# A change to a kernel

A Trainium2 kernel in Tile for eight cores. Each change is traced through the code before it is run; then its result is given, and at the end why.

## The inputs

From the reference program:

~~~python
D_MODEL = 2048
BATCH = 1
SEQ = 512
DEPTH = 1
D_MIX = D_MODEL
D_LRU = D_MIX // 2
D_RWKV = D_MIX - D_LRU
LRU_HEADS = 4
LRU_HEAD_DIM = D_LRU // LRU_HEADS
CONV_WIDTH = 4
LRU_C = 8.0
RWKV_HEAD_DIM = 64
RWKV_HEADS = D_RWKV // RWKV_HEAD_DIM
W_LORA = 64
A_LORA = 64
G_LORA = 160
RWKV_PROJ_W = 3 * D_RWKV + W_LORA + A_LORA + G_LORA
IN_W = 2 * D_LRU + RWKV_PROJ_W
D_FF = -(-8 * D_MODEL // (3 * 256)) * 256
N_MOD = 6
RMS_EPS = 1e-6
GN_EPS = 64e-5
L2_EPS = 1e-12
kernel_name = "hybrid_rglru_rwkv7_adaln_layer"
_IN_SPLITS = [D_LRU, 2 * D_LRU]
_RWKV_SPLITS = [int(s) for s in np.cumsum([D_RWKV, D_RWKV, D_RWKV, W_LORA, A_LORA])]
_first_inputs = setup_float32
~~~

## The kernel

This version passes the check below. Parts that the changes do not touch are left out, as marked.

~~~python
import concourse.bass as bass
from concourse import mybir
BF = mybir.dt.bfloat16
F32 = mybir.dt.float32
ACT = mybir.ActivationFunctionType
OP = mybir.AluOpType
AX = mybir.AxisListType
R8 = ("core_a", "core_b", "hbm")
GRP = [list(range(8))]
P = 128
T = 512
EXPM = -0.6065306597126334
# ... lines 13 to 26 left out
def bc(ap, shape):
    return ap.broadcast_to(shape)
def kernel(tc, ins, outs):
    nc = tc.nc
    v, s, g, pe, sy = nc.vector, nc.scalar, nc.gpsimd, nc.tensor, nc.sync
    ds = bass.ds
# ... lines 33 to 36 left out
    ):
# ... lines 38 to 41 left out
        def B(i, shape=None, dt=F32):
            cnt[0] += 1
            return psp.tile(shape or [P, 512], dt, name=f"b{i}_{cnt[0]}", offset=i * 2 * K)
        def L(shape, dt, name, off):
            return big.tile(shape, dt, name=name, offset=int(off * K))
        xnA = L([P, 8, 16, 64], BF, "xnA", 0)
# ... lines 48 to 51 left out
        xs = L([P, 16, 64], BF, "xs", 43)
        hT = L([P, 16, 514], BF, "hT", 48)
        wlo = L([P, 16, 288], BF, "wlo", 64.5)
        wk = L([P, 16, P], BF, "wk", 73.5)
        wr = L([P, 16, P], BF, "wr", 77.5)
        wv = L([P, 16, P], BF, "wv", 81.5)
        wlru = L([P, 16, P], BF, "wlru", 85.5)
        wgt = L([P, 16, P], BF, "wgt", 89.5)
        ya = L([P, 8, T], BF, "ya", 94)
        yb = L([P, 8, T], BF, "yb", 102)
        u_all = L([P, 8, T], BF, "u_all", 110)
        wout = L([P, 16, 256], BF, "wout", 118)
        lo_all = L([P, 3, 8, 64], BF, "lo_all", 126)
# ... lines 65 to 67 left out
        bdb = cst.tile([P, P], BF, name="bdb")
        cent = cst.tile([P, P], BF, name="cent")
# ... lines 70 to 80 left out
        pid = nc.partition_id()
# ... lines 82 to 85 left out
        def ld(dst, src, after=(), depth=3):
            i = sy.dma_start(out=dst, in_=src)
            for a_ in after:
                tc.add_manual_dep(raw(i), iname(a_), DEP, reason="order")
            if len(lds) >= depth:
                tc.add_manual_dep(raw(i), iname(lds[-depth]), DEP, reason="throttle")
            lds.append(i)
            return i
        def ldt(dst, src, **kw):
            return sy.dma_start(out=dst, in_=src)
        tokt = cst.tile([1, 16], F32, name="tokt")
        ntok = [0]
        def token():
            i = g.memset(tokt[:, ntok[0]:ntok[0] + 1], 0.0)
            ntok[0] += 1
            return i
# ... lines 102 to 107 left out
        wada = ins["w_ada"][0].rearrange("(p k) (m c) -> p k m c", k=16, m=6)
# ... lines 109 to 112 left out
        xin = ins["x"][0].rearrange("(a p) f -> p a f", p=P)
# ... lines 114 to 118 left out
        for i, n in enumerate(("rwkv_k_k", "rwkv_k_a", "rwkv_w0", "rwkv_a0")):
            g.dma_start(out=row2[6 + i:7 + i], in_=ins[n][0:1])
        g.dma_start(out=row2[10:14], in_=ins["conv_w"][0])
        win = ins["w_in"][0].rearrange("(k p) c -> p k c", p=P)
        def wload(w_, o_, after=(), n=2):
            e_ = 16 // n
            for q in range(n):
                ld(w_[:, q * e_:(q + 1) * e_], win[:, q * e_:(q + 1) * e_, ds(pid * P + o_, P)], after)
        w2p = cst.tile([P, P], BF, name="w2p")
        a2p = cst.tile([P, P], BF, name="a2p")
        g2a = cst.tile([P, P], BF, name="g2a")
        g2b = cst.tile([P, P], BF, name="g2b")
        row3 = cst.tile([7, P], BF, name="row3")
        wa_ = cst.tile([P, 2, P], BF, name="wa_")
        wx_ = cst.tile([P, 2, P], BF, name="wx_")
        xown = cst.tile([P, 4, 256], BF, name="xown")
        fgb = cst.tile([P, 256], BF, name="fgb")
        gfb = cst.tile([P, 256], BF, name="gfb_b")
        v.memset(w2p[64:128], 0.0)
        v.memset(a2p[0:64], 0.0)
        v.memset(g2b[0:96], 0.0)
        v.tensor_copy(idb[:], idf[:])
        v.tensor_scalar(nidb[:], idf[:], -1.0, None, OP.mult)
        v.memset(bdb[:], 0.0)
        v.memset(bdb[0:64, 0:64], 1.0)
        v.memset(bdb[64:128, 64:128], 1.0)
        v.tensor_scalar(bd64[:], bdb[:], 1.0 / 64, None, OP.mult)
        v.tensor_tensor(cent[:], idb[:], bd64[:], OP.subtract)
        mAK = cst.tile([P, 2, 64], BF, name="mAK")
        mAB = cst.tile([P, 2, 64], BF, name="mAB")
        mPN = cst.tile([P, 64], BF, name="mPN")
        id2 = cst.tile([P, 64], BF, name="id2")
        for a in range(2):
            h_ = slice(64 * a, 64 * a + 64)
            v.tensor_copy(mAK[h_], mk2[h_, :, h_])
            v.tensor_scalar(mAB[h_], mk2[h_, :, h_], -1.0, None, OP.mult)
            v.tensor_scalar(mPN[h_], mkn[h_, h_], -1.0, None, OP.mult)
            v.tensor_copy(id2[h_], idb[h_, h_])
# ... lines 157 to 159 left out
        v.memset(gne[:], 64e-5)
        v.memset(rme[:], 1e-6)
        nhf = cst.tile([P, 1], F32, name="nhf")
        v.memset(nhf[:], -0.5)
# ... lines 164 to 170 stand in the diff
            inc = cx.remote_dma_broadcast_einops(dst, src, remote_sem=sm, repeat=pat)
# ... lines 172 to 177 stand in the diff
        v.scalar_tensor_tensor(junk[:, 1152:2048], xo[:, 1152:2048], 1.0, xo[:, 1152:2048], OP.mult, OP.mult, accum_out=ssq[:, 1:2])
        v.tensor_tensor(rsx[:], ssq[:, 0:1], ssq[:, 1:2], OP.add)
        v.tensor_scalar(rsx[:], rsx[:], 1.0 / 2048, 1e-6, OP.mult, OP.add)
        g.tensor_tensor(rsx[:], rsx[:], nhf[0:64], OP.pow)
        v.tensor_scalar(xo[:], xo[:], rsx[:], None, OP.mult)
        pxt = B(0, [P, 16, 64], BF)
        for k in range(16):
# ... lines 185 to 191 stand in the diff
        pe.matmul(pr1[:, 12:16], lhsT=nrow[:], rhs=idb[0:4, 0:4], start=True, stop=True)
        col1 = cst.tile([P, 16], F32, name="col1")
        v.tensor_copy(col1[:], pr1[:, 0:16])
        bada = col1[:, 0:12].rearrange("p (t m) -> p m t", t=2)
        gmx, gfn = col1[:, 12:14], col1[:, 14:16]
        pa = B(7)
# ... lines 198 to 201 left out
                              start=k == 0, stop=k == 15)
        mod4 = cst.tile([P, 2, 2], F32, name="mod4")
        v.tensor_tensor(mod4[:], pa[:, 0:4].rearrange("p (m t) -> p m t", m=2), bada[:, 0:2], OP.add)
# ... lines 205 to 215 stand in the diff
            G_ = gsa[:, k // 2, 0, k % 2:k % 2 + 1]
            S_ = gsa[:, k // 2, 1, k % 2:k % 2 + 1]
            o_ = hT[:, k, 2:514].rearrange("p (r t) -> p r t", r=8)
            if k % 3 < 2:
                v.tensor_scalar(o_, xnA[:, :, k], G_, S_, OP.mult, OP.add)
            else:
                s.activation(o_, xnA[:, :, k], ACT.Identity, bias=S_, scale=G_)
        wa2 = L([P, 16, 4, 256], BF, "wa2", 0)
        rec_cm = tc.sbuf_pool(name="rec", bufs=1)
        rec = rec_cm.__enter__()
        def h1(n):
            return rec.tile([P, T], BF, tag="h1", bufs=10, name=n)
        def R_(shape, dt, n):
            return rec.tile(shape, dt, name=n)
        def l2(n):
            return rec.tile([P, T], F32, tag="l2", bufs=5, name=n)
        prf = cst.tile([P, 24], F32, name="prf")
        pr2 = B(6)
        pe.matmul(pr2[:, 0:14], lhsT=row2[:], rhs=idb[0:14, 0:14], start=True, stop=True)
        v.tensor_copy(prf[:, 0:14], pr2[:, 0:14])
        omu = cst.tile([P, 6], F32, name="omu")
        v.tensor_scalar(omu[:], prf[:, 0:6], -1.0, 1.0, OP.mult, OP.add)
        ka1 = cst.tile([P, 1], F32, name="ka1")
        v.tensor_scalar(ka1[:], prf[:, 7:8], -1.0, 1.0, OP.mult, OP.add)
        def pc(i):
            return prf[:, i:i + 1]
        MU, KK, KA, W0, A0, CW, CB, BA, BX, LAM, LNG, LNB, RKP = 0, 6, 7, 8, 9, 10, 14, 15, 16, 17, 18, 19, 20
# ... lines 243 to 250 stand in the diff
            v.scalar_tensor_tensor(out[:, 1:T], src[:, 0:T - 1], pc(MU + i), tmp[:, 1:T], OP.mult, OP.add)
        mixA = L([P, T], F32, "mixA", 35)
        mixB = L([P, T], F32, "mixB", 37)
        rn = L([P, T], F32, "rn", 39)
        sw = L([P, T], F32, "sw", 41)
        Gp = L([P, T], F32, "Gp", 43)
# ... lines 257 to 298 stand in the diff
        v.tensor_scalar(kkr[:], km[:], pc(KK), None, OP.mult)
# ... lines 300 to 318 stand in the diff
        s.activation(E3p[:, :, 1:65], Gp[:].rearrange("p (c t) -> p c t", t=64), ACT.Exp, scale=EXPM)
        s.activation(E2[:], Gp[:], ACT.Exp, scale=-EXPM)
# ... lines 321 to 412 stand in the diff
                    o_ = slice((h * 4 + j) * 64, (h * 4 + j) * 64 + 64)
                    for a in range(2):
                        pe.matmul(pPn[hsl[a], o_], lhsT=PT[hsl[a], h, j], rhs=PN[hsl[a], h, j], start=True, stop=True)
            if pPt is not None:
                for h in range(2):
                    for j in range(4):
                        o_ = slice((h * 4 + j) * 64, (h * 4 + j) * 64 + 64)
                        for a in range(2):
                            pe.matmul(pPt[hsl[a], o_], lhsT=PN[hsl[a], h, j], rhs=PT[hsl[a], h, j], start=True, stop=True)
            nPN = rot("PN")
            v.tensor_copy(nPN[:].rearrange("p h j t -> p (h j t)"), pPn[:])
            PN = nPN
            if pPt is not None:
                nPT = rot("PT")
                s.copy(nPT[:].rearrange("p h j t -> p (h j t)"), pPt[:])
                PT = nPT
            for h in range(2):
                for j in range(4):
                    o_ = slice((h * 4 + j) * 64, (h * 4 + j) * 64 + 64)
                    for a in range(2):
                        pe.matmul(pTT[hsl[a], o_], lhsT=PN[hsl[a], h, j], rhs=TTb[hsl[a], h, j], start=False, stop=True,
                                  skip_group_check=True)
# ... lines 435 to 476 stand in the diff
                for a in range(2):
                    pe.matmul(pX[hsl[a], j, h], lhsT=TTb[hsl[a], h, j], rhs=RA[hsl[a], j, h].rearrange("p w x -> p (w x)"),
                              start=True, stop=True)
# ... lines 480 to 492 stand in the diff
                    bk, kk_ = btok[hsl[a], j, hsl[h]], ktok[hsl[a], j, hsl[h]]
                    vv = vt[hsl[a], j, hsl[h]]
# ... lines 495 to 511 stand in the diff
        Sb = rec.tile([P, 64], BF, tag="Sb", bufs=8, name="Sb")
        v.tensor_copy(Sb[:], NDc[:, 0])
        DD = cst.tile([P, 8], F32, name="DD")
        v.tensor_tensor(DD[:, 0:7], eG[:, 0:7], eG[:, 1:8], OP.mult)
        def ft(n):
            return rec.tile([P, 64], F32, tag=n, bufs=2, name=n)
        qD = ft("qD")
# ... lines 519 to 525 stand in the diff
            Sbs.append(Sb)
            if c < 6:
                ee = ft("ee")
                v.scalar_tensor_tensor(ee[:], qD[:], eG[:, c + 1:c + 2], NDc[:, c + 1], OP.mult, OP.add)
            v.scalar_tensor_tensor(Sb[:], pS[:, 0:64], eG[:, c:c + 1], qD[:], OP.mult, OP.add)
# ... lines 531 to 541 stand in the diff
            for j in range(4):
# ... lines 543 to 551 stand in the diff
        fsc = cst.tile([P, 1], F32, name="fsc")
        def ystate(cs_):
            for c in cs_:
                a, j = c % 2, c // 2
                for h in range(2):
                    i_ = pe.matmul(pY[hsl[h], a, j * 64:j * 64 + 64], lhsT=Sbs[c][hsl[h]], rhs=RTc[hsl[h], c], start=False,
                                   stop=True, skip_group_check=True)
                    tc.add_manual_dep(raw(i_), iname(fence[0]), DEP, reason="row tiles share a bank")
        def gn(hf):
            hs = slice(hf * 256, hf * 256 + 256)
# ... lines 562 to 629 stand in the diff
            for t in range(2):
                for k in range(16):
                    pe.matmul(pm[:, m * 2 + t:m * 2 + t + 1], lhsT=wa2[:, k, m, t * P:(t + 1) * P], rhs=cs[:, k:k + 1],
                              start=k == 0, stop=k == 15)
        mod6 = cst.tile([P, 3, 2], F32, name="mod6")
        v.tensor_tensor(mod6[:], pm[:, 0:6].rearrange("p (m t) -> p m t", m=3), bada[:, 2:5], OP.add)
        shf = cst.tile([P, 2], BF, name="shf")
# ... lines 637 to 646 stand in the diff
        guin = ins["w_gu"][0].rearrange("(k p) c -> p k c", p=P)
        def gload(dst, o_, n):
            for q in range(2):
                src = guin[:, 8 * q:8 * q + 8, ds(pid * 704 + o_, n)]
                ld(dst[:, 8 * q:8 * q + 8], src if n <= P else src.rearrange("p k (m c) -> p k m c", c=P))
# ... lines 652 to 660 left out
        ld(wa2[:, :, 3], wada[:, :, 5, ds(pid * 256, 256)])
# ... lines 662 to 664 left out
        x2T = L([P, 2, T], F32, "x2T", 110)
        zz = L([P, 2, T], BF, "zz", 114)
        sqz = L([P, 2, T], BF, "sqz", 116)
        rsb = L([P, T], F32, "rsb", 126)
        ssg = cst.tile([8, T], F32, name="ssg")
        ssl = cst.tile([1, T], F32, name="ssl")
# ... lines 671 to 683 stand in the diff
        v.tensor_copy(z_all[:, :, :, 1], shfa[:])
        toks = []
        for hf in range(2):
            hs = slice(hf * 256, hf * 256 + 256)
            for t in range(2):
                for k in range(8):
                    pe.matmul(po[t][:, hs], lhsT=wout[:, 8 + k, t * P:(t + 1) * P], rhs=yb[:, k, hs], start=False, stop=k == 7,
                              skip_group_check=True)
                v.scalar_tensor_tensor(x2T[:, t, hs], po[t][:, hs], mod6[:, 0, t:t + 1], xoT[:, t, hs], OP.mult, OP.add)
                s.activation(sqz[:, t, hs], x2T[:, t, hs], ACT.Square)
                v.tensor_scalar(zz[:, t, hs], x2T[:, t, hs], Gf[:, t:t + 1], None, OP.mult)
            bcast(cc, z_all[:, :, :, 2 + hf * 256:258 + hf * 256], zz[:, :, hs], "R p t s -> S p R t s", sem[hf])
            toks.append(token())
            pss = B(5)
            for t in range(2):
                pe.matmul(pss[:, 0:256], lhsT=onb[:], rhs=sqz[:, t, hs], start=t == 0, stop=t == 1)
# ... lines 700 to 706 stand in the diff
        v.tensor_tensor(gfc[:], pgf[:, 0:256], gfb[:], OP.add)
        wd = L([P, 8, 5, 256], BF, "wd", 0)
        wdh = L([P, 4, 256], BF, "wdh", 20)
        x2k = L([P, 4, 256], F32, "x2k", 22)
        wdin = ins["w_down"][0].rearrange("(r q) f -> r q f", r=8)
        wdp = wdin.rearrange("(a b) q f -> b q a f", b=2)
        for b in range(2):
            ld(wdh[64 * b:64 * b + 64], wdp[b, 640:704])
        for r in range(8):
            ld(wd[:, r], wdin[r, 0:640].rearrange("(i p) f -> p i f", p=P))
# ... lines 717 to 719 left out
        act_all = ffn.tile([P, 8, 5, T], BF, name="act_all")
        act_h = ffn.tile([P, 9, T], BF, name="act_h")
        ca = tc.collective(replica_groups=GRP, shared_outs=[act_all[:], act_h[:]], sems=2)
        cc = ca.__enter__()
        sem = list(cc.sems)
# ... lines 725 to 729 left out
        def rstd(h2):
            hs2 = slice(h2 * 256, h2 * 256 + 256)
            prs = B(h2)
            pe.matmul(prs[:, 0:256], lhsT=onf[0:8], rhs=ssg[0:8, hs2], start=True, stop=True)
            s.preload_act_table_set("natural_log_exp_and_others")
            s.activation(rsb[:, hs2], prs[:, 0:256], ACT.Ln, scale=1.0 / 2048, bias=rme[:])
            s.activation(rsb[:, hs2], rsb[:, hs2], ACT.Exp, scale=-0.5)
        def gu(m, hf, bk):
            p_ = B(bk)
            r_ = slice(1, 258) if hf == 0 else slice(258, 514)
            n = 257 if hf == 0 else 256
            for k in range(16):
                pe.matmul(p_[:, 0:n], lhsT=gw(m, k), rhs=z_all[:, k // 2, k % 2, r_], start=k == 0, stop=k == 15)
            if hf == 0:
                s.copy(shb[:, m:m + 1], p_[:, 0:1])
                return p_[:, 1:257]
            return p_[:, 0:256]
        for hf in range(2):
            hs = slice(hf * 256, hf * 256 + 256)
            inc = 0
            for i in range(6):
# ... lines 751 to 772 left out
                if i == 0:
# ... lines 774 to 777 left out
                    for b in range(2):
                        inc += cc.remote_dma_broadcast_einops(act_h[64 * b:64 * b + 64, 1 - b:9 - b, hs], ac[0:64],
                                                              remote_sem=sem[hf], repeat="R p t -> S p R t")
                else:
                    v.tensor_tensor(tu[:], up_, rsb[:, hs], OP.mult)
                    v.scalar_tensor_tensor(ac[:], tu[:], ub_, sg[:], OP.add, OP.mult)
                    inc += cc.remote_dma_broadcast_einops(act_all[:, :, i - 1, hs], ac[:], remote_sem=sem[hf],
                                                          repeat="R p t -> S p R t")
            cc.wait_inc(sem[hf], inc, acquire=[act_all[:, :, :, hs], act_h[:, :, hs]])
# ... lines 787 to 794 left out
        cf = tc.collective(replica_groups=GRP, shared_outs=[x3_all[:]], sems=4)
        cc = cf.__enter__()
        sem = list(cc.sems)
# ... lines 798 to 802 left out
        for q in range(4):
# ... lines 804 to 819 left out
            bcast(cc, x3_all[:, q], pay[:], "R p f -> S p R f", sem[q])
# ... lines 821 to 825 left out
            for b in range(2):
                bs = slice(4 * b, 4 * b + 4)
                src = x3_all[:, q, bs, 0:128].bitcast(BF)
# ... lines 829 to 836 left out
~~~

## The check

Each version is built for the chip and then run in the instruction-level simulator with its race detector on. The run must end, and the outputs must be finite and agree with the reference within bounds. A version can fail by a data race, a semaphore race, a deadlock, NaN or inf, wrong values, a read of memory that it has not written, or a refusal by the build. The simulator fills memory that was never written with NaN and refuses most reads of bytes that still belong to an earlier tile. Tile gives a tile its slot at its first write; tiles of one tag take their slots in the order in which the code first writes them, while other ready work may be reordered; a deadlock over slots is found when the kernel is built.

## Change 1, to the kernel above

~~~diff
--- before.py
+++ after.py
@@ -164,7 +164,7 @@
         gsa = cst.tile([P, 8, 2, 2], F32, name="gsa")
         shfa = cst.tile([P, 8, 2], BF, name="shfa")
         lo_s = cst.tile([P, 3, 64], BF, name="lo_s")
-        cc1 = tc.collective(replica_groups=GRP, shared_outs=[xnA[:], gsa[:], lo_all[:], u_all[:], ya[:], shfa[:], yb[:]], sems=8)
+        cc1 = tc.collective(replica_groups=GRP, shared_outs=[xnA[:], gsa[:], lo_all[:], u_all[:], ya[:], shfa[:], yb[:]], sems=9)
         cc = cc1.__enter__()
         sem = list(cc.sems)
         def bcast(cx, dst, src, pat, sm):
@@ -172,6 +172,7 @@
             cx.wait_inc(sm, inc, acquire=[dst])
         cs = cst.tile([P, 16], BF, name="cs")
         s.activation(cs[:], cT[:], ACT.Silu)
+        s.preload_act_table_set("sigmoid_and_others")
         ssq = cst.tile([64, 2], F32, name="ssq")
         rsx = cst.tile([64, 1], F32, name="rsx")
         s.activation(junk[:, 0:1152], xo[:, 0:1152], ACT.Square, accum_out=ssq[:, 0:1])
@@ -185,7 +186,7 @@
             pe.transpose(pxt[:, k], xo[:, k * P:(k + 1) * P], idb[0:64, 0:64])
         v.tensor_copy(xs[:, 0:8], pxt[:, 0:8])
         s.copy(xs[:, 8:16], pxt[:, 8:16])
-        bcast(cc, xnA[:], xs[:], "R p k t -> S p R k t", sem[5])
+        xinc = [cc.remote_dma_broadcast_einops(xnA[:, :, 0:8], xs[:, 0:8], remote_sem=sem[5], repeat="R p k t -> S p R k t")]
         pr1 = B(6)
         for t in range(2):
             pe.matmul(pr1[:, t * 6:t * 6 + 6], lhsT=brow[:, t * P:(t + 1) * P], rhs=idb[0:6, 0:6], start=True, stop=True)
@@ -205,11 +206,15 @@
         gs = cst.tile([P, 2, 2], F32, name="gs")
         v.scalar_tensor_tensor(gs[:, 0], mod4[:, 1], 1.0, gmx, OP.add, OP.mult)
         v.tensor_copy(gs[:, 1], mod4[:, 0])
-        bcast(cc, gsa[:], gs[:], "R p m t -> S p R m t", sem[0])
+        ginc = cc.remote_dma_broadcast_einops(gsa[:], gs[:], remote_sem=sem[0], repeat="R p m t -> S p R m t")
+        xinc.append(cc.remote_dma_broadcast_einops(xnA[:, :, 8:16], xs[:, 8:16], remote_sem=sem[8], repeat="R p k t -> S p R k t"))
         t0 = token()
-        wload(wk, 3072, (t0,))
+        cc.wait_inc(sem[5], xinc[0], acquire=[xnA[:, :, 0:8]])
+        cc.wait_inc(sem[0], ginc, acquire=[gsa[:]])
+        cc.wait_inc(sem[8], xinc[1], acquire=[xnA[:, :, 8:16]])
         for q in range(2):
-            ld(wlo[:, 8 * q:8 * q + 8], win[:, 8 * q:8 * q + 8, 5120:5408])
+            ld(wlo[:, 8 * q:8 * q + 8], win[:, 8 * q:8 * q + 8, 5120:5408], (t0,))
+        wload(wk, 3072)
         ldt(w2p[0:64], ins["rwkv_w2"][0])
         ldt(a2p[64:128], ins["rwkv_a2"][0], depth=4)
         for k in range(16):
@@ -243,8 +248,6 @@
         def proj(w_, p_, ks):
             for k in ks:
                 pe.matmul(p_[:], lhsT=w_[:, k], rhs=hT[:, k, 2:514], start=k == 0, stop=k == 15)
-        pk = B(1)
-        proj(wk, pk, range(16))
         def mix(src, i, out, tmp):
             s.activation(tmp[:], src[:], ACT.Identity, scale=omu[:, i:i + 1])
             v.tensor_copy(out[:, 0:1], tmp[:, 0:1])
@@ -257,42 +260,40 @@
         cm = L([P, T], BF, "cm", 45)
         v.memset(cm[:], 1.0)
         v.memset(cm[:].rearrange("p (c t) -> p c t", t=64)[:, :, 0:1], 0.0)
+        E3p = R_([P, 8, 66], BF, "E3p")
+        v.memset(E3p[:, :, 0:1], 1.0)
         v.tensor_copy(hown[:], hT[:, :, ds(pid * 64 + 1, 65)])
         plo = B(0)
+        plo3 = plo[:, 0:195].rearrange("p (i t) -> p i t", i=3)
         for i, o_ in enumerate((0, 128, 160)):
             for k in range(16):
                 pe.matmul(plo[:, i * 65:i * 65 + 65], lhsT=wlo[:, k, o_:o_ + P], rhs=hown[:, k], start=k == 0, stop=k == 15)
-        lm = cst.tile([P, 3, 64], F32, name="lm")
-        for i in range(3):
-            s.activation(lm[:, i], plo[:, i * 65 + 1:i * 65 + 65], ACT.Identity, scale=omu[:, 3 + i:4 + i])
-            v.scalar_tensor_tensor(lm[:, i], plo[:, i * 65:i * 65 + 64], pc(MU + 3 + i), lm[:, i], OP.mult, OP.add)
+        lm = L([P, 3, 64], F32, "lm", 37)
+        lm2 = L([P, 3, 64], F32, "lm2", 38)
+        v.tensor_tensor(lm[:], plo3[:, :, 1:65], bc(omu[:, 3:6].unsqueeze(2), [P, 3, 64]), OP.mult)
+        v.tensor_tensor(lm2[:], plo3[:, :, 0:64], bc(prf[:, 3:6].unsqueeze(2), [P, 3, 64]), OP.mult)
+        v.tensor_tensor(lm[:], lm[:], lm2[:], OP.add)
+        s.activation(lo_s[0:64, 0], lm[0:64, 0], ACT.Tanh)
         s.activation(lo_s[:, 1:3], lm[:, 1:3], ACT.Sigmoid)
-        s.activation(lo_s[0:64, 0], lm[0:64, 0], ACT.Tanh)
         v.tensor_copy(lo_s[64:128, 0], lm[64:128, 0])
         bcast(cc, lo_all[:], lo_s[:], "R p a t -> S p a R t", sem[1])
         t1k = token()
-        wload(wr, 2048)
+        pk = B(1)
+        proj(wk, pk, range(16))
+        for q in range(2):
+            ld(wv[:, 8 * q:8 * q + 8], win[:, 8 * q:8 * q + 8, ds(pid * P + 4096, P)], (t1k,) if q else ())
         ldt(g2a[:], ins["rwkv_g2"][0][0:128], depth=4)
         ldt(g2b[96:128], ins["rwkv_g2"][0][128:160], depth=5)
-        for q in range(2):
-            ld(wv[:, 8 * q:8 * q + 8], win[:, 8 * q:8 * q + 8, ds(pid * P + 4096, P)], (t1k,) if q else ())
         wload(wlru, 0)
         for i, n in enumerate(("conv_b", "lru_ba", "lru_bx", "lru_lambda")):
             ldt(row3[i:i + 1], ins[n][0:1], depth=4 + i)
-        wload(wgt, 1024)
         ldt(row3[4:5], ins["rwkv_ln_g"][0:1], depth=4)
         ldt(row3[5:6], ins["rwkv_ln_b"][0:1], depth=4)
         ldt(row3[6:7], ins["rwkv_r_k"][0].rearrange("h k -> (h k)").unsqueeze(0), depth=4)
+        wload(wr, 2048)
+        wload(wgt, 1024)
         ldt(wa_[:], ins["lru_wa"][0, 0].rearrange("(k p) c -> p k c", p=P), depth=4)
         ldt(wx_[:], ins["lru_wx"][0, 0].rearrange("(k p) c -> p k c", p=P), depth=4)
-        for q in range(2):
-            ld(wout[:, 8 * q:8 * q + 8], ins["w_out"][0].rearrange("(k p) c -> p k c", p=P)[:, 8 * q:8 * q + 8])
-        for m in range(3):
-            for q in range(2):
-                ld(wa2[:, 8 * q:8 * q + 8, m], wada[:, 8 * q:8 * q + 8, 2 + m, ds(pid * 256, 256)])
-        ld(xown[:], xin[:, :, ds(pid * 256, 256)])
-        ldt(fgb[:], ins["final_norm_g"].rearrange("(o f) -> o f", o=1).broadcast_to([P, 256]), depth=4)
-        ldt(gfb[:], ins["b_ada"][0:1, ds(pid * 256 + 5 * 2048, 256)].broadcast_to([P, 256]), depth=4)
         km = h1("km")
         mix(pk, 1, km, mixA)
         kkr = L([P, T], BF, "kkr", 46)
@@ -300,19 +301,17 @@
         sq = L([P, T], BF, "sq", 47)
         v.tensor_tensor(sq[:], kkr[:], kkr[:], OP.mult)
         lo_f = [lo_all[:, i].rearrange("p r t -> p (r t)") for i in range(3)]
-        E3p = R_([P, 8, 66], BF, "E3p")
-        v.memset(E3p[:, :, 0:1], 1.0)
         pw, pav = B(2), B(3)
         pe.matmul(pw[:], lhsT=w2p[:], rhs=lo_f[0], start=True, stop=True)
         pe.matmul(pav[:], lhsT=a2p[:], rhs=lo_f[0], start=True, stop=True)
         s.activation(sw[:], pw[:], ACT.Sigmoid, bias=pc(W0))
         av = h1("av")
         s.activation(av[:], pav[:], ACT.Sigmoid, bias=pc(A0))
+        s.preload_act_table_set("natural_log_exp_and_others")
         v.tensor_tensor_scan(Gp[:], cm[:], sw[:], 0.0, OP.mult, OP.add)
         psq = B(5)
         pe.matmul(psq[:], lhsT=bdb[:], rhs=sq[:], start=True, stop=True)
         v.tensor_scalar(rn[:], psq[:], 1e-24, None, OP.max)
-        s.preload_act_table_set("natural_log_exp_and_others")
         s.activation(rn[:], rn[:], ACT.Ln)
         s.activation(rn[:], rn[:], ACT.Exp, scale=-0.5)
         E2 = h1("E2")
@@ -321,92 +320,91 @@
         eG = R_([P, 8], F32, "eG")
         s.activation(eG[:], Gp[:].rearrange("p (c t) -> p c t", t=64)[:, :, 63], ACT.Exp, scale=EXPM)
         c8 = lambda t_: t_[:].rearrange("p (c t) -> p c t", t=64)
-        pr = B(4)
-        proj(wr, pr, range(16))
-        pg = B(6)
-        pe.matmul(pg[:], lhsT=g2a[:], rhs=lo_f[1], start=True, stop=False)
-        pe.matmul(pg[:], lhsT=g2b[:], rhs=lo_f[2], start=False, stop=True)
         al = h1("al")
         v.tensor_tensor(al[:], kkr[:], rn[:], OP.mult)
         ar = R_([P, 2, 8, 64], BF, "ar")
-        v.tensor_tensor(ar[:, 0], c8(al), E3p[:, :, 0:64], OP.mult)
         bh = h1("bh")
         v.tensor_tensor(bh[:], al[:], av[:], OP.mult)
+        v.tensor_tensor(ar[:, 0], c8(al), E3p[:, :, 0:64], OP.mult)
         v.tensor_tensor(bh[:], bh[:], E2[:], OP.mult)
-        rm = h1("rm")
-        mix(pr, 0, rm, mixB)
-        v.tensor_tensor(ar[:, 1], c8(rm), E3p[:, :, 1:65], OP.mult)
+        kp = h1("kp")
+        kh = h1("kh")
+        g.tensor_scalar(kp[:], av[:], pc(KA), ka1[:], OP.mult, OP.add)
+        g.tensor_tensor(kp[:], kp[:], km[:], OP.mult)
+        v.tensor_tensor(kh[:], kp[:], E2[:], OP.mult)
+        def low(n):
+            return tc.high_priority(offset=-n)
+        vm = R_([P, T], BF, "vm")
+        pv = B(4)
+        proj(wv, pv, range(16))
+        mix(pv, 2, vm, mixA)
+        pg = B(6)
         gT = R_([P, T], BF, "gT")
+        with low(100):
+            pe.matmul(pg[:], lhsT=g2a[:], rhs=lo_f[1], start=True, stop=False)
+            pe.matmul(pg[:], lhsT=g2b[:], rhs=lo_f[2], start=False, stop=True)
         s.copy(gT[:], pg[:])
-        AB = R_([P, 2, 4, 2, 64], BF, "AB")
-        AK = R_([P, 2, 4, 2, 64], BF, "AK")
+        AB1 = R_([P, 2, 4, 64], BF, "AB1")
+        AK = R_([P, 2, 2, 4, 64], BF, "AK")
         def rot(n):
             return rec.tile([P, 2, 4, 64], BF, tag=n, bufs=2, name=n)
         def tsl(c):
             return slice(c * 64, c * 64 + 64)
-        def low(n):
-            return tc.high_priority(offset=-n)
         hsl = [slice(0, 64), slice(64, 128)]
-        pAB = B(2, [P, 2, 4, 128])
-        pPN = B(0, [P, 2, 512])
-        PN = rot("PN")
-        for j in range(4):
-            for a in range(2):
-                c = 2 * j + a
-                for h in range(2):
-                    pe.matmul(pAB[hsl[a], h, j].rearrange("p (w t) -> p w t", w=2), lhsT=bh[hsl[h], tsl(c)], rhs=ar[hsl[h], :, c],
-                              start=True, stop=True)
-                    pe.matmul(pPN[hsl[a], h, j * 64:j * 64 + 64], lhsT=ar[hsl[h], 0, c], rhs=bh[hsl[h], tsl(c)], start=True, stop=True)
-        for h in range(2):
-            v.tensor_tensor(AB[:, h].rearrange("p j w t -> p j (w t)"), pAB[:, h],
-                            bc(mAB[:].rearrange("p w t -> p (w t)").unsqueeze(1), [P, 4, P]), OP.mult)
-        v.tensor_tensor(PN[:], pPN[:, :, 0:256].rearrange("p h (j t) -> p h j t", j=4),
-                        bc(mPN[:].unsqueeze(1).unsqueeze(1), [P, 2, 4, 64]), OP.mult)
+        m4 = lambda m_: bc(m_.unsqueeze(1).unsqueeze(1), [P, 2, 4, 64])
+        pp4 = lambda p_, w: p_[:, :, w * 256:w * 256 + 256].rearrange("p h (j t) -> p h j t", j=4)
+        pPP = B(2, [P, 2, 512])
+        PN, PT0 = rot("PN"), R_([P, 2, 4, 64], BF, "PT0")
+        def pair(dst, w, lf, rf):
+            for j in range(4):
+                for a in range(2):
+                    c = 2 * j + a
+                    for h in range(2):
+                        pe.matmul(dst[hsl[a], h, w * 256 + j * 64:w * 256 + j * 64 + 64], lhsT=lf(h, c), rhs=rf(h, c), start=True, stop=True)
+        f_al = lambda h, c: ar[hsl[h], 0, c]
+        f_rr = lambda h, c: ar[hsl[h], 1, c]
+        f_bh = lambda h, c: bh[hsl[h], tsl(c)]
+        f_kh = lambda h, c: kh[hsl[h], tsl(c)]
+        pair(pPP, 0, f_al, f_bh)
+        pair(pPP, 1, f_bh, f_al)
+        v.tensor_tensor(PN[:], pp4(pPP, 0), m4(mPN[:]), OP.mult)
+        v.tensor_tensor(PT0[:], pp4(pPP, 1), m4(mAB[:, 0]), OP.mult)
         TTb = rot("TTb")
-        v.tensor_tensor(TTb[:], AB[:, :, :, 0], bc(id2[:].unsqueeze(1).unsqueeze(1), [P, 2, 4, 64]), OP.add)
-        vm = R_([P, T], BF, "vm")
-        kp = h1("kp")
-        kh = h1("kh")
-        v.tensor_scalar(kp[:], av[:], pc(KA), ka1[:], OP.mult, OP.add)
-        v.tensor_tensor(kp[:], kp[:], km[:], OP.mult)
-        v.tensor_tensor(kh[:], kp[:], E2[:], OP.mult)
-        pAK = B(4, [P, 2, 4, 128])
-        for j in range(4):
-            for a in range(2):
-                c = 2 * j + a
-                for h in range(2):
-                    pe.matmul(pAK[hsl[a], h, j].rearrange("p (w t) -> p w t", w=2), lhsT=kh[hsl[h], tsl(c)], rhs=ar[hsl[h], :, c],
-                              start=True, stop=True)
-        plru, pv, pr3, pgt = B(7), B(1), B(6), B(6)
-        with low(300):
-            proj(wv, pv, range(16))
-        with low(350):
-            proj(wlru, plru, range(16))
+        v.tensor_tensor(TTb[:], PT0[:], m4(id2[:]), OP.add)
+        pAK0 = B(0, [P, 2, 512])
+        pair(pAK0, 0, f_kh, f_al)
+        plru, pr3, pgt, pr = B(7), B(5), B(5), B(6)
+        with low(100):
             pe.matmul(pr3[:, 0:7], lhsT=row3[:], rhs=idb[0:7, 0:7], start=True, stop=True)
             v.tensor_copy(prf[:, 14:21], pr3[:, 0:7])
             hb = cst.tile([P, 2], F32, name="hb")
             v.tensor_scalar(hb[:], prf[:, 15:17], 0.5, None, OP.mult)
-        with low(450):
+        with low(200):
+            proj(wlru, plru, range(16))
+        with low(350):
+            proj(wr, pr, range(16))
+        with low(500):
             proj(wgt, pgt, range(16))
         uf = l2("uf")
-        def conv0():
+        ub = h1("ub")
+        rk, rm, gl = h1("rk"), h1("rm"), R_([P, T], BF, "gl")
+        rkb = cst.tile([P, P], BF, name="rkb")
+        g.tensor_scalar(rkb[:], bdb[:], pc(RKP), None, OP.mult)
+        g.tensor_scalar(gl[:], gT[:], pc(LNG), 0.0, OP.mult, OP.add)
+        def conv():
             v.tensor_scalar(uf[:], plru[:], pc(CW + 3), pc(CB), OP.mult, OP.add)
-        def convk(k):
-            d = 3 - k
-            v.scalar_tensor_tensor(uf[:, d:T], plru[:, 0:T - d], pc(CW + k), uf[:, d:T], OP.mult, OP.add)
-        def mAKop(h):
-            v.tensor_tensor(AK[:, h].rearrange("p j w t -> p j (w t)"), pAK[:, h],
-                            bc(mAK[:].rearrange("p w t -> p (w t)").unsqueeze(1), [P, 4, P]), OP.mult)
+            for k in range(3):
+                d = 3 - k
+                v.scalar_tensor_tensor(uf[:, d:T], plru[:, 0:T - d], pc(CW + k), uf[:, d:T], OP.mult, OP.add)
         vt = R_([P, 4, P], BF, "vt")
         btok = R_([P, 4, P], BF, "btok")
         ktok = R_([P, 4, P], BF, "ktok")
         RA = R_([P, 4, 2, 2, 64], BF, "RA")
-        mix(pv, 2, vm, mixA)
         pTT = B(2, [P, 512])
         pe.matmul(pTT[:], lhsT=idb[:], rhs=TTb[:].rearrange("p h j t -> p (h j t)"), start=True, stop=True, skip_group_check=True)
-        PT = AB[:, :, :, 0]
+        PT = PT0
         for st in range(1, 6):
-            pPn = B(0)
+            pPn = B(4)
             pPt = B(3) if st < 5 else None
             for h in range(2):
                 for j in range(4):
@@ -435,42 +433,69 @@
             TTb = rot("TTb")
             s.copy(TTb[:].rearrange("p h j t -> p (h j t)"), pTT[:])
             if st == 1:
-                mAKop(0)
-                mAKop(1)
-                conv0()
-                for k in range(3):
-                    convk(k)
-                ub = h1("ub")
-                v.tensor_copy(ub[:], uf[:])
-                bcast(cc, u_all[:], ub[:], "R p t -> S p R t", sem[2])
-            if st == 2:
-                pbt = B(4)
+                v.tensor_tensor(AK[:, 0], pp4(pAK0, 0), m4(mAK[:, 0]), OP.mult)
+                pbt = B(0)
+                for j in range(4):
+                    pe.matmul(pbt[:, j * P:(j + 1) * P], lhsT=vm[:, j * P:(j + 1) * P], rhs=cent[:], start=True, stop=True)
+                s.copy(vt[:].rearrange("p j x -> p (j x)"), pbt[:])
+                pbt = B(1)
                 for j in range(4):
                     pe.matmul(pbt[:, j * P:(j + 1) * P], lhsT=ar[:, 0, 2 * j:2 * j + 2].rearrange("p c t -> p (c t)"), rhs=idb[:],
                               start=True, stop=True)
                 v.tensor_copy(RA[:, :, :, 0], pbt[:].rearrange("p (j h x) -> p j h x", j=4, h=2))
-                pbt = B(5)
+            if st == 2:
+                pbt = B(0)
                 for j in range(4):
                     pe.matmul(pbt[:, j * P:(j + 1) * P], lhsT=bh[:, j * P:(j + 1) * P], rhs=nidb[:], start=True, stop=True)
                 s.copy(btok[:].rearrange("p j x -> p (j x)"), pbt[:])
+                lt = cst.tile([P, 8], F32, name="lt")
+                v.tensor_scalar(lt[:, 0:1], pc(LAM), -1.0, pc(LAM), OP.mult, OP.max)
+                s.activation(lt[:, 1:2], lt[:, 0:1], ACT.Exp, scale=-1.0)
+                v.tensor_scalar(lt[:, 2:3], lt[:, 1:2], 1.0, None, OP.add)
+                s.activation(lt[:, 3:4], lt[:, 2:3], ACT.Ln)
+                v.tensor_scalar(lt[:, 4:5], lt[:, 2:3], -1.0, None, OP.add)
+                v.tensor_scalar(lt[:, 5:6], lt[:, 4:5], 0.0, None, OP.is_equal)
+                v.tensor_tensor(lt[:, 4:5], lt[:, 4:5], lt[:, 5:6], OP.add)
+                v.tensor_tensor(lt[:, 3:4], lt[:, 3:4], lt[:, 5:6], OP.add)
+                v.reciprocal(lt[:, 4:5], lt[:, 4:5])
+                v.tensor_tensor(lt[:, 3:4], lt[:, 3:4], lt[:, 4:5], OP.mult)
+                v.tensor_tensor(lt[:, 3:4], lt[:, 3:4], lt[:, 1:2], OP.mult)
+                v.tensor_scalar(lt[:, 6:7], pc(LAM), -1.0, 0.0, OP.mult, OP.max)
+                v.tensor_tensor(lt[:, 6:7], lt[:, 6:7], lt[:, 3:4], OP.add)
+                v.tensor_scalar(lt[:, 7:8], lt[:, 6:7], -8.0, None, OP.mult)
+                v.tensor_scalar(lt[:, 6:7], lt[:, 6:7], -4.0, None, OP.mult)
+                conv()
+                g.tensor_copy(ub[:], uf[:])
+                uinc = cc.remote_dma_broadcast_einops(u_all[:], ub[:], remote_sem=sem[2], repeat="R p t -> S p R t")
+                tu_ = token()
             if st == 3:
-                pbt = B(4)
+                pbt = B(0)
                 for j in range(4):
                     pe.matmul(pbt[:, j * P:(j + 1) * P], lhsT=kh[:, j * P:(j + 1) * P], rhs=idb[:], start=True, stop=True)
                 s.copy(ktok[:].rearrange("p j x -> p (j x)"), pbt[:])
+                pak = B(1)
+                for j in range(4):
+                    for h in range(2):
+                        o_ = slice((j * 2 + h) * 64, (j * 2 + h) * 64 + 64)
+                        for a in range(2):
+                            pe.matmul(pak[hsl[a], o_], lhsT=AK[hsl[a], 0, h, j], rhs=vt[hsl[a], j, h * 64:h * 64 + 64], start=True, stop=True)
+                v.tensor_copy(RA[:, :, :, 1], pak[:].rearrange("p (j h x) -> p j h x", j=4, h=2))
             if st == 4:
-                pvt = B(5)
-                for j in range(4):
-                    pe.matmul(pvt[:, j * P:(j + 1) * P], lhsT=vm[:, j * P:(j + 1) * P], rhs=cent[:], start=True, stop=True)
-                s.copy(vt[:].rearrange("p j x -> p (j x)"), pvt[:])
-        pak = B(1)
-        for j in range(4):
-            for h in range(2):
-                o_ = slice((j * 2 + h) * 64, (j * 2 + h) * 64 + 64)
-                for a in range(2):
-                    pe.matmul(pak[hsl[a], o_], lhsT=AK[hsl[a], h, j, 0], rhs=vt[hsl[a], j, h * 64:h * 64 + 64], start=True, stop=True)
-        v.tensor_copy(RA[:, :, :, 1], pak[:].rearrange("p (j h x) -> p j h x", j=4, h=2))
-        pX = B(4, [P, 4, 2, 128])
+                mix(pr, 0, rm, mixB)
+                v.tensor_tensor(ar[:, 1], c8(rm), E3p[:, :, 1:65], OP.mult)
+                g.tensor_tensor(rk[:], rm[:], kp[:], OP.mult)
+                cc.wait_inc(sem[2], uinc, acquire=[u_all[:]])
+                s.preload_act_table_set("gelu_apprx_tanh_and_others")
+        wo_in = ins["w_out"][0].rearrange("(k p) c -> p k c", p=P)
+        ld(wout[:, 0:8], wo_in[:, 0:8], (tu_,))
+        for m in range(3):
+            for q in range(2):
+                ld(wa2[:, 8 * q:8 * q + 8, m], wada[:, 8 * q:8 * q + 8, 2 + m, ds(pid * 256, 256)])
+        ld(xown[:], xin[:, :, ds(pid * 256, 256)])
+        ld(wout[:, 8:16], wo_in[:, 8:16])
+        ldt(fgb[:], ins["final_norm_g"].rearrange("(o f) -> o f", o=1).broadcast_to([P, 256]), depth=4)
+        ldt(gfb[:], ins["b_ada"][0:1, ds(pid * 256 + 5 * 2048, 256)].broadcast_to([P, 256]), depth=4)
+        pX = B(3, [P, 4, 2, 128])
         Xb = R_([P, 4, 2, 2, 64], BF, "Xb")
         for j in range(4):
             for h in range(2):
@@ -480,13 +505,14 @@
         for gi in range(2):
             (s.copy if gi == 0 else v.tensor_copy)(
                 Xb[:, 2 * gi:2 * gi + 2].rearrange("p j h w x -> p j h (w x)"), pX[:, 2 * gi:2 * gi + 2])
-        pMN = B(2, [P, 2, 2, 4, 64])
-        pRT = B(0, [P, 2, 512])
+        pP1 = B(6, [P, 2, 512])
+        pair(pP1, 0, f_bh, f_rr)
+        pair(pP1, 1, f_kh, f_rr)
+        pMN = B(0, [P, 2, 2, 4, 64])
         MT = R_([P, 4, 2, 64], BF, "MT")
         ND = R_([P, 4, 2, 64], F32, "ND")
         RT = R_([P, 4, 2, 64], BF, "RT")
         for j in range(4):
-            js = slice(j * 64, j * 64 + 64)
             for h in range(2):
                 for a in range(2):
                     W_, XV = Xb[hsl[a], j, h, 0], Xb[hsl[a], j, h, 1]
@@ -495,17 +521,10 @@
                     pe.matmul(pMN[hsl[h], a, 0, j], lhsT=W_, rhs=bk, start=True, stop=True)
                     pe.matmul(pMN[hsl[h], a, 1, j], lhsT=bk, rhs=XV, start=True, stop=False)
                     pe.matmul(pMN[hsl[h], a, 1, j], lhsT=kk_, rhs=vv, start=False, stop=True)
-        e4 = eG[:].rearrange("p (j a) -> p j a", a=2)
-        for a in range(2):
-            s.copy(MT[:, :, a], pMN[:, a, 0])
-            v.tensor_tensor(ND[:, :, a], pMN[:, a, 1], bc(e4[:, :, a].unsqueeze(2), [P, 4, 64]), OP.mult)
-        for j in range(4):
-            js = slice(j * 64, j * 64 + 64)
-            for h in range(2):
-                for a in range(2):
-                    pe.matmul(pRT[hsl[h], a, js], lhsT=Xb[hsl[a], j, h, 0], rhs=AB[hsl[a], h, j, 1], start=True, stop=True)
-        for a in range(2):
-            v.tensor_tensor(RT[:, :, a], pRT[:, a, 0:256].rearrange("p (j t) -> p j t", j=4), ar[:, 1, a::2], OP.add)
+        e4 = eG[:].rearrange("p (j a) -> p a j", a=2)
+        ja = lambda t_: t_[:].rearrange("p j a x -> p a j x")
+        s.copy(ja(MT), pMN[:, :, 0])
+        v.tensor_tensor(ja(ND), pMN[:, :, 1], bc(e4.unsqueeze(3), [P, 2, 4, 64]), OP.mult)
         NDc = ND[:].rearrange("p j a x -> p (j a) x")
         MTc = MT[:].rearrange("p j a x -> p (j a) x")
         RTc = RT[:].rearrange("p j a x -> p (j a) x")
@@ -519,7 +538,7 @@
         v.scalar_tensor_tensor(qD[:], NDc[:, 0], eG[:, 1:2], NDc[:, 1], OP.mult, OP.add)
         Sbs = [None, Sb]
         for c in range(1, 7):
-            pS = B(4 + c % 2)
+            pS = B(2 + c % 2)
             for h in range(2):
                 pe.matmul(pS[hsl[h], 0:64], lhsT=MTc[hsl[h], c], rhs=Sb[hsl[h]], start=True, stop=True)
             Sb = rec.tile([P, 64], BF, tag="Sb", bufs=8, name="Sb")
@@ -531,11 +550,20 @@
             if c < 6:
                 qD = ft("qD")
                 v.scalar_tensor_tensor(qD[:], pS[:, 0:64], DD[:, c:c + 1], ee[:], OP.mult, OP.add)
+            if c == 1:
+                v.tensor_tensor(AB1[:], pp4(pP1, 0), m4(mAB[:, 1]), OP.mult)
+                pRT = B(0, [P, 2, 512])
+                for j in range(4):
+                    for h in range(2):
+                        for a in range(2):
+                            pe.matmul(pRT[hsl[h], a, j * 64:j * 64 + 64], lhsT=Xb[hsl[a], j, h, 0], rhs=AB1[hsl[a], h, j], start=True, stop=True)
+                v.tensor_tensor(ja(RT), pRT[:, :, 0:256].rearrange("p a (j t) -> p a j t", j=4),
+                                ar[:, 1].rearrange("p (j a) t -> p a j t", a=2), OP.add)
+                v.tensor_tensor(AK[:, 1], pp4(pP1, 1), m4(mAK[:, 1]), OP.mult)
         ysq = h1("ysq")
         rs = R_([P, T], F32, "rs")
         t1 = R_([P, T], F32, "t1")
         ybo = R_([P, T], BF, "ybo")
-        gl = R_([P, T], BF, "gl")
         bvg = R_([P, T], F32, "bvg")
         pY = B(6, [P, 2, 512])
         def ylocal():
@@ -543,9 +571,9 @@
                 js = slice(j * 64, j * 64 + 64)
                 for h in range(2):
                     for a in range(2):
-                        pe.matmul(pY[hsl[h], a, js], lhsT=vt[hsl[a], j, hsl[h]], rhs=AK[hsl[a], h, j, 1],
+                        pe.matmul(pY[hsl[h], a, js], lhsT=vt[hsl[a], j, hsl[h]], rhs=AK[hsl[a], 1, h, j],
                                   start=j == 0, stop=False, skip_group_check=True)
-                        pe.matmul(pY[hsl[h], a, js], lhsT=Xb[hsl[a], j, h, 1], rhs=AB[hsl[a], h, j, 1],
+                        pe.matmul(pY[hsl[h], a, js], lhsT=Xb[hsl[a], j, h, 1], rhs=AB1[hsl[a], h, j],
                                   start=False, stop=False, skip_group_check=True)
             fence.append(v.tensor_copy(fsc[:], pY[:, 1, 255:256]))
         fence = []
@@ -562,68 +590,51 @@
             yv = pY[:, :, hf * 128:hf * 128 + 128].rearrange("p a (j t) -> p j a t", t=64)
             r4 = lambda t_: t_[:, hs].rearrange("p (j a t) -> p j a t", a=2, t=64)
             s.activation(r4(ysq), yv, ACT.Square)
-            pvr = B(2 + hf)
+            pvr = B(1 - hf)
             pe.matmul(pvr[:, 0:256], lhsT=bd64[:], rhs=ysq[:, hs], start=True, stop=True)
             v.tensor_tensor(r4(t1), yv, r4(gl), OP.mult)
             s.activation(rs[:, hs], pvr[:, 0:256], ACT.Ln, bias=gne[:])
             s.activation(rs[:, hs], rs[:, hs], ACT.Exp, scale=-0.5)
             v.tensor_tensor(t1[:, hs], t1[:, hs], rs[:, hs], OP.mult)
             v.tensor_tensor(ybo[:, hs], t1[:, hs], bvg[:, hs], OP.add)
-        lt = cst.tile([P, 8], F32, name="lt")
         up = R_([P, 2, T], BF, "up")
-        v.tensor_scalar(lt[:, 0:1], pc(LAM), -1.0, pc(LAM), OP.mult, OP.max)
-        s.activation(lt[:, 1:2], lt[:, 0:1], ACT.Exp, scale=-1.0)
-        v.tensor_scalar(lt[:, 2:3], lt[:, 1:2], 1.0, None, OP.add)
-        s.activation(lt[:, 3:4], lt[:, 2:3], ACT.Ln)
-        v.tensor_scalar(lt[:, 4:5], lt[:, 2:3], -1.0, None, OP.add)
-        v.tensor_scalar(lt[:, 5:6], lt[:, 4:5], 0.0, None, OP.is_equal)
-        v.tensor_tensor(lt[:, 4:5], lt[:, 4:5], lt[:, 5:6], OP.add)
-        v.tensor_tensor(lt[:, 3:4], lt[:, 3:4], lt[:, 5:6], OP.add)
-        v.reciprocal(lt[:, 4:5], lt[:, 4:5])
-        v.tensor_tensor(lt[:, 3:4], lt[:, 3:4], lt[:, 4:5], OP.mult)
-        v.tensor_tensor(lt[:, 3:4], lt[:, 3:4], lt[:, 1:2], OP.mult)
-        v.tensor_scalar(lt[:, 6:7], pc(LAM), -1.0, 0.0, OP.mult, OP.max)
-        v.tensor_tensor(lt[:, 6:7], lt[:, 6:7], lt[:, 3:4], OP.add)
-        v.tensor_scalar(lt[:, 7:8], lt[:, 6:7], -8.0, None, OP.mult)
-        v.tensor_scalar(lt[:, 6:7], lt[:, 6:7], -4.0, None, OP.mult)
+        v.tensor_copy(up[:], u_all[:, ds((pid // 2) * 2, 2)])
+        pgr, pgi = B(4), B(5)
+        for k in range(2):
+            pe.matmul(pgr[:], lhsT=wa_[:, k], rhs=up[:, k], start=k == 0, stop=k == 1)
+        ge = h1("ge")
+        rg, ig, aa, m2 = l2("rg"), l2("ig"), l2("aa"), l2("m2")
+        s.activation(rg[:], pgr[:], ACT.Tanh, bias=hb[:, 0:1], scale=0.5)
+        s.activation(ge[:], pgt[:], ACT.Gelu_apprx_tanh)
+        for k in range(2):
+            pe.matmul(pgi[:], lhsT=wx_[:, k], rhs=up[:, k], start=k == 0, stop=k == 1)
+        s.activation(ig[:], pgi[:], ACT.Tanh, bias=hb[:, 1:2], scale=0.5)
+        s.preload_act_table_set("natural_log_exp_and_others")
+        s.activation(m2[:], rg[:], ACT.Exp, scale=lt[:, 7:8], bias=lt[:, 7:8])
+        s.activation(aa[:], rg[:], ACT.Exp, scale=lt[:, 6:7], bias=lt[:, 6:7])
+        g.tensor_scalar(ig[:], ig[:], 1.0, 0.5, OP.add, OP.mult)
+        v.tensor_scalar(m2[:], m2[:], 1.0, -1e-38, OP.subtract, OP.min)
+        g.tensor_tensor(ig[:], ig[:], uf[:], OP.mult)
+        s.activation(m2[:], m2[:], ACT.Ln, scale=-1.0)
+        s.activation(m2[:], m2[:], ACT.Exp, scale=0.5)
         with low(100):
-            rk = h1("rk")
-            v.tensor_tensor(rk[:], rm[:], kp[:], OP.mult)
-            rkb = cst.tile([P, P], BF, name="rkb")
-            v.tensor_scalar(rkb[:], bdb[:], pc(RKP), None, OP.mult)
-            pbo = B(3)
+            pbo = B(0)
             pe.matmul(pbo[:], lhsT=rkb[:], rhs=rk[:], start=True, stop=True)
-            v.tensor_scalar(gl[:], gT[:], pc(LNG), None, OP.mult)
             v.tensor_tensor(bvg[:], pbo[:], vm[:], OP.mult)
             v.scalar_tensor_tensor(bvg[:], bvg[:], pc(LNB), gT[:], OP.add, OP.mult)
-        ge = h1("ge")
-        s.activation(ge[:], pgt[:], ACT.Gelu_apprx_tanh)
-        v.tensor_copy(up[:], u_all[:, ds((pid // 2) * 2, 2)])
-        pgr, pgi = B(0), B(1)
-        for k in range(2):
-            pe.matmul(pgr[:], lhsT=wa_[:, k], rhs=up[:, k], start=k == 0, stop=k == 1)
-        for k in range(2):
-            pe.matmul(pgi[:], lhsT=wx_[:, k], rhs=up[:, k], start=k == 0, stop=k == 1)
-        rg, ig, aa, m2 = l2("rg"), l2("ig"), l2("aa"), l2("m2")
-        s.activation(rg[:], pgr[:], ACT.Tanh, bias=hb[:, 0:1], scale=0.5)
-        s.activation(ig[:], pgi[:], ACT.Tanh, bias=hb[:, 1:2], scale=0.5)
-        s.preload_act_table_set("natural_log_exp_and_others")
-        s.activation(aa[:], rg[:], ACT.Exp, scale=lt[:, 6:7], bias=lt[:, 6:7])
-        s.activation(m2[:], rg[:], ACT.Exp, scale=lt[:, 7:8], bias=lt[:, 7:8])
-        v.scalar_tensor_tensor(ig[:], ig[:], 1.0, uf[:], OP.add, OP.mult)
-        v.tensor_scalar(m2[:], m2[:], -1.0, 1.0, OP.mult, OP.add)
-        v.tensor_scalar(m2[:], m2[:], 1e-38, None, OP.max)
-        s.activation(m2[:], m2[:], ACT.Ln)
-        s.activation(m2[:], m2[:], ACT.Exp, scale=0.5)
+        v.memset(m2[:, 0:1], 1.0)
+        v.tensor_tensor(ig[:], ig[:], m2[:], OP.mult)
+        v.tensor_tensor_scan(rg[:], aa[:], ig[:], 0.0, OP.mult, OP.add)
+        yao = R_([P, T], BF, "yao")
+        v.tensor_tensor(yao[:], rg[:], ge[:], OP.mult)
         ylocal()
         ystate(range(1, 4))
         gn(0)
-        v.memset(m2[:, 0:1], 1.0)
-        v.scalar_tensor_tensor(ig[:], ig[:], 0.5, m2[:], OP.mult, OP.mult)
-        v.tensor_tensor_scan(rg[:], aa[:], ig[:], 0.0, OP.mult, OP.add)
-        yao = R_([P, T], BF, "yao")
-        v.tensor_tensor(yao[:], rg[:], ge[:], OP.mult)
-        bcast(cc, ya[:], yao[:], "R p t -> S p R t", sem[3])
+        sends = []
+        def send(dst, src, sm):
+            sends.append((sm, cc.remote_dma_broadcast_einops(dst, src, remote_sem=sm, repeat="R p t -> S p R t"), dst))
+        send(yb[:, :, 0:256], ybo[:, 0:256], sem[6])
+        send(ya[:], yao[:], sem[3])
         ystate(range(4, 8))
         pm = B(2)
         for m in range(3):
@@ -637,10 +648,11 @@
         v.tensor_copy(shf[:], mod6[:, 1])
         Gf = cst.tile([P, 2], F32, name="Gf")
         v.scalar_tensor_tensor(Gf[:], mod6[:, 2], 1.0, gfn, OP.add, OP.mult)
-        bcast(cc, shfa[:], shf[:], "R p t -> S p R t", sem[4])
-        bcast(cc, yb[:, :, 0:256], ybo[:, 0:256], "R p t -> S p R t", sem[6])
         gn(1)
-        bcast(cc, yb[:, :, 256:512], ybo[:, 256:512], "R p t -> S p R t", sem[7])
+        send(yb[:, :, 256:512], ybo[:, 256:512], sem[7])
+        send(shfa[:], shf[:], sem[4])
+        for i in (1, 0, 2, 3):
+            cc.wait_inc(sends[i][0], sends[i][1], acquire=[sends[i][2]])
         cc1.__exit__(None, None, None)
         wguA = L([P, 16, 4, P], BF, "wguA", 32)
         wguB = L([P, 16, 7, P], BF, "wguB", 64.5)
@@ -671,13 +683,13 @@
         cz = tc.collective(replica_groups=GRP, shared_outs=[z_all[:, :, :, 2:514], ssg[:]], sems=4)
         cc = cz.__enter__()
         sem = list(cc.sems)
-        pxo = B(4, [P, 2, 512], BF)
+        pxo = B(5, [P, 2, 512], BF)
         for t in range(2):
             for q in range(4):
                 pe.transpose(pxo[:, t, q * P:(q + 1) * P], xown[:, q, t * P:(t + 1) * P], idb[:])
         xoT = rec.tile([P, 2, 512], BF, name="xoT")
         s.copy(xoT[:], pxo[:])
-        po = [B(0), B(1)]
+        po = [B(4), B(3)]
         for t in range(2):
             for k in range(8):
                 pe.matmul(po[t][:], lhsT=wout[:, k, t * P:(t + 1) * P], rhs=ya[:, k], start=k == 0, stop=False, skip_group_check=True)
@@ -700,7 +712,7 @@
             s.copy(ssl[0:1, hs], pss[0:1, 0:256])
             bcast(cc, ssg[0:8, hs], ssl[0:1, hs], "R p t -> S (R p) t", sem[2 + hf])
         cz.__exit__(None, None, None)
-        pgf = B(3)
+        pgf = B(2)
         for k in range(16):
             pe.matmul(pgf[:, 0:256], lhsT=bc(cs[:, k:k + 1], [P, P]), rhs=wa2[:, k, 3], start=k == 0, stop=k == 15)
         gfc = cst.tile([P, 256], F32, name="gfc")
~~~

### Trace

1. Hunks in order.
   - sems 8 to 9, plus a `sigmoid_and_others` preload.
   - xnA goes out in two halves (sem[5], sem[8]); gsa uses sem[0]. The three waits come after token t0, and wlo now loads ahead of wk.
   - The wk projection (bank 1) moves. lm and lm2 go to `big` at 37 and 38. The lo mix uses broadcast `tensor_tensor`. Loads are reordered.
   - E3p's memset and the log/exp preload move. pr/pg move; kp is on Pool; pv is in bank 4.
   - AB/AK are split into PT0, AB1 and AK by w. pPP is in banks 2-3, pAK0 in 0-1, pr in 6, pgt and pr3 in 5, pPn in 4.
   - RA[:, :, :, 1], lt and rm move into the st loop; vt, RA[:, :, :, 0], conv and the u send move to other trips of it. The late loads follow.
   - pX is in banks 3-4, pP1 in 6-7, pMN in 0-1, pS in 2/3, pRT in 0-1 inside c == 1.
   - pvr, pgr, pgi, pbo change banks. The RG-LRU algebra is rewritten. Sends are collected and waited on later.
   - pxo goes to bank 5, po to 4 and 3, pgf to 2.

2. First exchange. Does xnA's second half arrive unguarded? `xinc[0]` counts on sem[5], `ginc` on sem[0], `xinc[1]` on sem[8]. Each semaphore has one broadcast, and each wait uses the value returned by its own send. hT reads `xnA[:, :, k]` and gsa after all three acquires. Index 8 exists because `sems=9`. The slices have 8 k-values on both sides. Every core issues its three sends before its first wait, so no core can starve another.

3. xs spans 43 to 45 KiB (16*64*2 = 2048 bytes), and Gp starts at 43. Gp is first written by the scan, which depends on sw, lo_all, lo_s and hown, hence on hT and the sem[8] wait. The xs tile's release also depends on the send as an accessor. Closed.

4. lm takes 768 bytes at 37, lm2 768 at 38; mixB covers 37 to 39 and is named by an earlier `L` call. Does lm overwrite mixB? A slot is given at first write. mixB is first written by `mix(pr, 0, rm, mixB)` in st 4; lm's last readers are the Tanh, Sigmoid and copy before the sem[1] broadcast. The order is lm, then mixB.

5. Lo mix values: `plo3` is columns 0:195 as [3, 65]; 1:65 is the current token, 0:64 the previous one. omu[:, 3:6] and prf[:, 3:6] match the old 3+i and MU+3+i. Each `tensor_tensor` has one PSUM input, which the Trainium skill (PSUM page) permits for VectorE. Rows 64:128 of lo_s[:, 0] are still copied.

6. Pair contents. Old AB w=0 was bh against al under mAB[:, 0]; PT0 is `pair(pPP, 1, f_bh, f_al)` times `m4(mAB[:, 0])`, the same. PN is al against bh under mPN, unchanged. AK0 is kh against al, AB1 bh against rr, AK1 kh against rr, with masks 0, 1, 1. First trip j=0, a=0, h=0: c=0, partitions 0:64, bank offset 0, columns 0:64. Last trip j=3, a=1, h=1: c=7, second bank, partitions 64:128, w*256+192 to w*256+256. The maximum column is 512, which fits one bank.

7. Row tiles. In `pair` the operands sit at hsl[h] and the output bank is h, so the two row tiles write different banks. In pMN and pRT operands are at hsl[a] and the bank is a. In pak, pX and the squaring loop, row tile a writes quadrants of hsl[a]. The skill's PSUM page reports the measured collision for one bank × quadrant, and none of these new layouts shares one. The pY state matmuls keep the manual fence.

8. Bank succession.
   - Bank 0: plo, pAK0, three pbt, pMN, pRT, pbo, pvr of gn(1). AK[:, 0] reads pAK0 in st 1 before pbt's first write.
   - Bank 1: pk (read by mix), pAK0, pbt, pak, pMN, pRT, pvr of gn(0).
   - Bank 2: pw, pPP, pTT, pS for even c, pm, pgf. Bank 3: pav, pPP, pPt, pX, pS for odd c, po[1].
   - Bank 4: pv, five pPn, pX, pgr, po[0]. Bank 5: psq, pr3, pgt, pgi, pxo, pss.
   - Bank 6: pg, pr, pP1, pY. Bank 7: plru, pP1, pY.
   
   Could a tile be held past its successor's first write? pgt is read by `ge` before the pgi matmuls; plru's last read is conv in st 2, and pr's is mix in st 4, both ahead of pP1; AB1 and AK[:, 1] read pP1 inside c == 1, before ylocal. Each release is reached without its successor.

9. h1 has 10 buffers. First-write order: km, av, E2, al, bh, kp, kh, ub, rm, rk, then ge and ysq. ge reuses km's slot, free after kp; ysq reuses av's, free after bh and kp. l2 has 5: uf, rg, ig, m2, aa; exactly 5, so no reuse is required. No slot cycle appears.

10. Names read before written? ar[:, 1] is written in st 4; its first readers are pP1's f_rr pairs after the loop. vt is written in st 1, read by pak in st 3. gT precedes gl. prf[:, 14:21] is copied before conv, rkb, gl and lt. up reads u_all after the st 4 acquire. lt is written in st 2, before m2's Exp. E3p column 0 is memset early.

11. Pool operands: kp, rk, rkb, gl, ub and ig use av, km, rm, bdb, prf, gT, uf: all SBUF. PSUM is not touched by GpSimd. The waits between successive in-place Pool writes and all cross-engine waits come from Tile.

12. Algebra. Old: max(1 - m2, 1e-38), Ln, Exp(0.5). New: min(m2 - 1, -1e-38), Ln with scale -1: the same argument. Does min leave zero or a positive value? At m2 = 1 the result is -1e-38, and Ln sees 1e-38 as before. The gate is (ig + 1)*0.5*uf*m2 with m2[:, 0] = 1; the factors match.

13. MT and ND: pMN[:, :, 0] is [P, a, j, x], and ja gives p a j x. e4 becomes p a j 1 broadcast to 64. RT adds ar[:, 1] as (j a). Chunk c = 2j+a throughout. ACT and DVE read the same pMN banks, and Tile serializes same-bank accesses of two engines.

14. u: send in st 2, wait in st 4. Pool order is ub copy, send, tu_, then rk, then the wait; rk needs rm and kp, not u_all. wout's load waits on tu_, and wlru, wr, wgt are issued earlier on SP, so no load that conv needs is behind it. Final sends use sems 6, 3, 7, 4, each waited once with its own count before `cc1.__exit__`. Tokens t0, t1k, tu_ and two more visible fit 16 columns.

15. Table sets: lt's Exp and Ln fall under the log/exp set; Tanh and Gelu follow the gelu preload, the gn pieces the later log/exp preload. The skill's ScalarE page says loads are placed where an activation needs one, so a missing member would cost time rather than values.

16. Forecast. The riskiest new access is pP1 in banks 6-7 over pr and plru. It closes because `mix(pr, 0, rm, mixB)` in st 4 and conv in st 2 are their last readers, and f_rr itself depends on rm. The helpers in the left-out lines remain a residual doubt. No fault follows from the printed lines, so a pass is expected.

Verdict before the run: it passes the check (chance of passing: 75 in 100).

### Result

The version passed the check.

## Why change 1 passed

A near version read memory that it had not written, or went out of bounds:

~~~text
concourse.bass_interp.WorkerFailure: Worker process crashed during simulation: 1 (exit code 1), 3 (exit code 1), 4 (exit code 1), 6 (exit code 1), 7 (exit code 1)
Worker 1 raised RuntimeError: Attempt to read data for sbuf tensor ya_118 (id: 19) accessed memory that's uninitialized
(The other workers' errors are in this exception's `raised`, and on stderr.)
~~~

From that version to this one:

~~~diff
--- before.py
+++ after.py
@@ -631,4 +631,9 @@
         ystate(range(1, 4))
         gn(0)
+        sends = []
+        def send(dst, src, sm):
+            sends.append((sm, cc.remote_dma_broadcast_einops(dst, src, remote_sem=sm, repeat="R p t -> S p R t"), dst))
+        send(yb[:, :, 0:256], ybo[:, 0:256], sem[6])
+        send(ya[:], yao[:], sem[3])
         ystate(range(4, 8))
         pm = B(2)
@@ -644,8 +649,9 @@
         Gf = cst.tile([P, 2], F32, name="Gf")
         v.scalar_tensor_tensor(Gf[:], mod6[:, 2], 1.0, gfn, OP.add, OP.mult)
-        bcast(cc, shfa[:], shf[:], "R p t -> S p R t", sem[4])
-        bcast(cc, yb[:, :, 0:256], ybo[:, 0:256], "R p t -> S p R t", sem[6])
         gn(1)
-        bcast(cc, yb[:, :, 256:512], ybo[:, 256:512], "R p t -> S p R t", sem[7])
+        send(yb[:, :, 256:512], ybo[:, 256:512], sem[7])
+        send(shfa[:], shf[:], sem[4])
+        for i in (1, 0, 2, 3):
+            cc.wait_inc(sends[i][0], sends[i][1], acquire=[sends[i][2]])
         cc1.__exit__(None, None, None)
         wguA = L([P, 16, 4, P], BF, "wguA", 32)
~~~

The easiest break is at the output exchange, where the change replaces the old broadcasts by deferred sends. A shared buffer such as `ya` is filled by peers, and this core's accesses to it wait for the count when they come after a `wait_inc` that names it in `acquire=`. The old kernel had `bcast(cc, ya[:], yao[:], "R p t -> S p R t", sem[3])`, whose helper ends in `cx.wait_inc(sm, inc, acquire=[dst])`.

Change 1 deletes that line, and `rhs=ya[:, k]` still feeds the `po[t]` matmuls. What fills `ya` now is `send(ya[:], yao[:], sem[3])`, and what orders the read is the loop `for i in (1, 0, 2, 3)`, whose first trip declares sem[3] with `acquire=[ya[:]]`. The other trips cover both halves of `yb` and `shfa`.

The near version lacks exactly these lines: it has neither the send of `ya` nor a wait for it, while its `shfa` and `yb` broadcasts are complete. Its message, "sbuf tensor ya_118 (id: 19) accessed memory that's uninitialized", fits: nothing had written `ya` when it was read. That the reader is the `po[t]` matmul is likely; the message names only the tensor. The rule comes from the settled meaning of `wait_inc` and from the message.

On a chip. No chip run of this version is shown, and a pass in the simulator leaves that open.

The trace in hindsight. The forecast was right. Step 14 decided it, though briefly: it lists "sems 6, 3, 7, 4, each waited once with its own count before `cc1.__exit__`", but never follows `ya` to its reader, so the near version's danger is closed only by implication. Step 16 names pP1 in banks 6-7 as riskiest; the near run points at the `ya` exchange.

Step 8's bank numbers recount correctly, and `ge` does read pgt before the pgi matmuls. Step 10's "E3p column 0 is memset early" holds. Step 14 is false where it says "Pool order is ub copy, send, tu_, then rk, then the wait": a default `wait_inc` executes nothing and holds no engine, so it has no place in Pool's order; it makes later accesses of `u_all` wait for the count. Step 5's "Each `tensor_tensor` has one PSUM input" fits two of the three in the lo mix; the third reads lm and lm2, both in SBUF. Neither slip touches the verdict.

Step 2 rested on the meaning of the returned counts. The pass settles the doubts over bank succession and slots in the simulator.

To carry over. When a broadcast helper that sends and acquires is split into separate sends and later waits, check for each shared buffer that a send still fills it and that a wait naming it in `acquire=` precedes its first reader.
